# A change to a kernel

A Trainium2 kernel in raw Bass. Each change is traced through the code before it is run; then its result is given, and at the end why.

## The inputs

From the reference program:

~~~python
D_MODEL = 1024
BATCH = 1
SEQ = 256
DEPTH = 2
DEC_BATCH = 8
DEC_SEQ = 16
PAST_LEN = 128
CHUNK = 64
N_META = 16
MIX_WIDTH = D_MODEL
ATTN_WIDTH = MIX_WIDTH // 2
POOL_WIDTH = MIX_WIDTH - ATTN_WIDTH
HEAD_DIM = 64
N_HEADS = ATTN_WIDTH // (2 * HEAD_DIM)
POOL_WINDOWS = (2, 4, 8, 16)
N_POOL_GROUPS = len(POOL_WINDOWS)
POOL_GROUP_WIDTH = POOL_WIDTH // N_POOL_GROUPS
POOL_STATE = max(POOL_WINDOWS) - 1
IN_COLS = 3 * ATTN_WIDTH + POOL_WIDTH
N_EXPERTS = 16
N_EXPERT_GROUPS = 4
EXPERTS_PER_GROUP = N_EXPERTS // N_EXPERT_GROUPS
TOP_K = 2
D_EXPERT = D_MODEL // 2
Q_BLOCK = 128
ALPHA = (2 * DEPTH) ** 0.25
BETA = (8 * DEPTH) ** -0.25
LN_EPS = 1e-5
kernel_name = 'hybrid_stream_diffattn_pool_grouped_moe'
_drawn_inputs = setup_inputs
def setup_inputs(seed: int = 0) -> dict:
    key = jax.random.key(seed)
    ks = jax.random.split(key, 24)
    f32 = jnp.float32
    def nrm(k, shape, scale):
        return jax.random.normal(k, shape, f32) * scale
    v_col_scale = jnp.ones((IN_COLS,), f32).at[2 * ATTN_WIDTH:3 * ATTN_WIDTH].set(BETA)
    return {
        'x_prompt': nrm(ks[0], (BATCH, SEQ, D_MODEL), 1.0),
        'x_sample': nrm(ks[1], (DEC_BATCH, DEC_SEQ, D_MODEL), 1.0),
        'cache_k': nrm(ks[2], (DEPTH, DEC_BATCH, PAST_LEN, N_HEADS, 2 * HEAD_DIM), 1.0),
        'cache_v': nrm(ks[3], (DEPTH, DEC_BATCH, PAST_LEN, N_HEADS, 2 * HEAD_DIM), BETA),
        'state_pool': nrm(ks[4], (DEPTH, DEC_BATCH, POOL_STATE, POOL_WIDTH), 1.0),
        'meta_tokens': nrm(ks[5], (N_META, D_MODEL), 1.0),
        'ln_in_g': 1.0 + nrm(ks[6], (D_MODEL,), 0.05),
        'ln_in_b': nrm(ks[7], (D_MODEL,), 0.02),
        'w_in': nrm(ks[8], (DEPTH, D_MODEL, IN_COLS), D_MODEL ** -0.5) * v_col_scale,
        'lambda_qk': nrm(ks[9], (DEPTH, 4, HEAD_DIM), 0.1),
        'subln_w': 1.0 + nrm(ks[10], (DEPTH, 2 * HEAD_DIM), 0.05),
        'w_pool': nrm(ks[11], (DEPTH, N_POOL_GROUPS, POOL_GROUP_WIDTH, POOL_GROUP_WIDTH), POOL_GROUP_WIDTH ** -0.5),
        'pool_scale': 1.0 + nrm(ks[12], (DEPTH, POOL_WIDTH), 0.1),
        'w_out': nrm(ks[13], (DEPTH, MIX_WIDTH, D_MODEL), MIX_WIDTH ** -0.5 * BETA),
        'ln1_g': 1.0 + nrm(ks[14], (DEPTH, D_MODEL), 0.05),
        'ln1_b': nrm(ks[15], (DEPTH, D_MODEL), 0.02),
        'router_w': nrm(ks[16], (D_MODEL, N_EXPERTS), D_MODEL ** -0.5),
        'router_b': nrm(ks[17], (N_EXPERTS,), 0.01),
        'w_gate': nrm(ks[18], (DEPTH, N_EXPERTS, D_MODEL, D_EXPERT), D_MODEL ** -0.5),
        'w_up': nrm(ks[19], (DEPTH, N_EXPERTS, D_MODEL, D_EXPERT), D_MODEL ** -0.5),
        'w_down': nrm(ks[20], (DEPTH, N_EXPERTS, D_EXPERT, D_MODEL), D_EXPERT ** -0.5 * BETA),
        'ln2_g': 1.0 + nrm(ks[21], (DEPTH, D_MODEL), 0.05),
        'ln2_b': nrm(ks[22], (DEPTH, D_MODEL), 0.02),
    }
def setup_inputs(seed=0):
    import zlib
    import numpy as np
    out = dict(_drawn_inputs(seed))
    spreads = {}
    factors = {}
    for name, (base, spread) in spreads.items():
        noise = np.random.default_rng([zlib.crc32(name.encode()), seed]).standard_normal(out[name].shape)
        drawn = base * np.exp(spread * noise) if base else spread * noise
        out[name] = __import__('jax').numpy.asarray(drawn.astype(out[name].dtype))
    for name, factor in factors.items():
        out[name] = (out[name] * factor).astype(out[name].dtype)
    return out
~~~

## The kernel

This version passes the check below. Parts that the changes do not touch are left out, as marked.

~~~python
from contextlib import ExitStack
import numpy as np
import concourse.bass as bass
from concourse import mybir
F32 = mybir.dt.float32
F32R = mybir.dt.float32r
I32 = mybir.dt.int32
U32 = mybir.dt.uint32
ALU = mybir.AluOpType
ACT = mybir.ActivationFunctionType
X = mybir.AxisListType.X
DEPTH, D, NMETA, SEQ, DB, DS, PAST = 2, 1024, 16, 256, 8, 16, 128
P = 128
KT = D // P
HEADS, HD = 4, 64
AW = HEADS * 2 * HD
NTOK = NMETA + SEQ + DB * DS
TC = [16, 144, 272, 0]
TN = [128, 128, 128, 16]
DEC = TC[2]
NE, NG, EPG = 16, 4, 4
# ... lines 22 to 30 left out
NEG = -1e30
# ... lines 32 to 37 left out
C_ID, C_LN, C_HALF, C_EARLY = 0, 128, 128 + 16 * NORMS, 130 + 16 * NORMS
C_TRI = C_EARLY
C_ONE, C_D1, C_D0, C_DD, C_DM = C_TRI + 128, C_TRI + 256, C_TRI + 528, C_TRI + 672, C_TRI + 928
C_IOTA = C_TRI + 1056
C_PG, C_ROW, C_POOL = (C_IOTA + n for n in (128, 132, 148))
C_SUB, C_SCALE, C_RW, C_RB, C_END = (C_POOL + n for n in (64, 66, 74, 202, 218))
# ... lines 44 to 65 left out
    for col, first, n in ((C_D1, 128, 272), (C_D0, 0, 144)):
# ... lines 67 to 86 left out
def tiles_of(l):
    return range(4) if l + 1 < DEPTH else range(3)
# ... lines 89 to 126 left out
def program(nc, t, o):
    ctx = ExitStack()
    with ctx:
        start = {}
        def sb(name, shape, dt=F32):
            out = ctx.enter_context(nc.sbuf_tensor(name, shape, dt))
            start[name] = nc.sbuf_base - 4 * int(np.prod(shape[1:]))
            return out
# ... lines 135 to 138 left out
        PS = ctx.enter_context(nc.psum_tensor("PS", [P, 8, 512], F32))
        ring = sb("ring", [P, SLOTS, CH])
        H = sb("H", [P, 4, D])
        FT = sb("FT", [P, KT, NTOK])
        QK = sb("QK", [P, 2 * HEADS * NTOK])
        CT = sb("CT", [P, C_END - 0])
        M = sb("M", [P, 7216])
        N = sb("N", [P, 4885])
# ... lines 147 to 151 left out
        stats = sb("stats", [P, 4, 16])
# ... lines 153 to 155 left out
        ident, tri, ones = (CT[:, c:c + P] for c in (C_ID, C_TRI, C_ONE))
# ... lines 157 to 180 left out
        hot = [N[:, 1300 + 512 * k:1812 + 512 * k].rearrange("p (t s) -> p t s", t=4) for k in range(2)]
        vals = N[:, 2324:2708].rearrange("p (t k n) -> p t k n", t=4, k=2)
        place = N[:, 2708:2716].rearrange("p (t k) -> p t k", t=4)
        mask = N[:, 2716:2780].rearrange("p (t e) -> p t e", t=4)
        oh = N[:, 272:400].rearrange("p (t k e) -> p t k e", t=4, k=2)
        ex = [N[:, 172 + 16 * i:188 + 16 * i] for i in range(4)]
        wide_p = N[:, 236:268].rearrange("p (k e) -> p k e", k=2)
        pick_p, psum_p = N[:, 268:270], N[:, 270:271]
        sel, t0, wide2 = N[:, 32:48], N[:, 48:64], N[:, 64:96].rearrange("p (k e) -> p k e", k=2)
        pairs6 = N[:, 96:120].rearrange("p (g n) -> p g n", g=NG)
        score, tied, pen = N[:, 120:124], N[:, 124:128], N[:, 128:132]
        top8, e12 = N[:, 132:140], N[:, 140:142]
        negmax, esum = N[:, 142:146], N[:, 146:150]
# ... lines 194 to 201 stand in the diff
        rw = CT[:, C_RW:C_RW + KT * NE].rearrange("p (k e) -> p k e", k=KT)
        rb_ = CT[:, C_RB:C_RB + NE]
        xg = [M[:, 1024 * i:1024 * i + 1024] for i in range(2)]
        x_hi = [rounded(f"x_hi{i}", "M", 2048 + 1024 * i, 1024) for i in range(2)]
        x_lo = [rounded("x_lo0", "N", 3840, 1024), rounded("x_lo1", "DD", 0, 1024)]
        w_hi = [rounded(f"w_hi{i}", buf, at, SUB) for i, (buf, at) in
                enumerate((("QK", 0), ("N", 2816), ("QK", SUB), ("QK", 2 * SUB)))]
# ... lines 209 to 211 left out
        FTlo = rounded("FTlo", "FT", 0, KT * NTOK)[:, :].rearrange("p (k n) -> p k n", k=KT)
        wo_hi = [rounded(f"wo_hi{i}", "ring", s * CH, CH)[:, :].rearrange("p (k n) -> p k n", k=KT)
                 for i, s in enumerate((1, 4))]
# ... lines 215 to 261 left out
        xo_hi, xo_lo, wo_hi_done, wo_lo_done = sem("xo_hi"), sem("xo_lo"), sem("wo_hi_done"), sem("wo_lo_done")
# ... lines 263 to 265 left out
        op_ps, res_done = sem("op_ps"), sem("res_done")
        xs_out = sem("xs_out")
        lg_ps, lg_max, ex_done, mask_done, rank_ps, rank_read = (
            sem("lg_ps"), sem("lg_max"), sem("ex_done"), sem("mask_done"), sem("rank_ps"), sem("rank_read"))
        hot_done, idx_in, idx_ps, idx_ready, routed = (
            sem("hot_done"), sem("idx_in"), sem("idx_ps"), sem("idx_ready"), sem("routed"))
# ... lines 272 to 290 left out
        seat0_done, shared = sem("seat0_done"), sem("shared")
# ... lines 292 to 333 left out
        def xo_rows(k, j):
            c = slice(TC[j], TC[j] + TN[j])
            lo = OTlo[:, k, c] if k < HEADS else D4lo[:, k - HEADS, c]
            return (XOq if k < 2 and TN[j] == P else XOhi)[:, k, c], lo
        def out_bank(n):
            return (0, 2, 0, 6)[n]
# ... lines 340 to 352 stand in the diff
        DVE_TURNS = 4
        def sum_count(l, n):
            return sum(len(order(LN2[m])) for m in range(l)) + n + 1
# ... lines 356 to 361 left out
        def turn_rows(n, half, rows):
# ... lines 363 to 370 left out
        def _(sp):
# ... lines 372 to 427 left out
            for l in range(DEPTH):
# ... lines 429 to 431 left out
                for s in (1, 3, 2) if l > 0 else range(4):
                    load_in(l, s, more if l > 0 else 0, rb)
                    if l == 0 and s == 0:
# ... lines 435 to 439 left out
                        sp.dma_start(CT[:, C_EARLY:C_END], t["table"][:, C_EARLY:C_END]).then_inc(consts_in, 16)
                for half, s in enumerate(OUT_SLOT):
                    sp.wait_ge(proj_ps, 16 * l + 1 + max(POS[4 * s + c] for c in range(4)))
                    load(s, t["w_out"][l, :, 512 * half:512 * half + 512].rearrange("(k p) n -> p k n", p=P))
                    if l == 0:
                        if half == 0:
                            sp.wait_ge(zeros_set, 1)
                        sp.dma_start(ys[half][0:768, :].rearrange("(a p) n -> p a n", p=64),
                                     zeros.unsqueeze(1).broadcast_to([64, 12, D])).then_inc(ys_zero, 16)
# ... lines 449 to 470 left out
        def _(pe):
# ... lines 472 to 485 left out
            def turn_sum(l, n):
                q = LN1[l]
                j = order(q)[n]
                pe.wait_ge(res_done, 4 * l + n + 1)
                pe.wait_ge(hx_dve, TURNED[q] + n)
                pe.wait_ge(hx_act, TURNED[q] + n)
                for ks in (range(DVE_TURNS), range(DVE_TURNS, KT)):
                    for k in ks:
                        bank, at = turned_at(q, n, k)
                        mm = pe.transpose(PS[:, bank, at:at + TN[j]], H[0:TN[j], j, k * P:(k + 1) * P],
                                          ident[0:TN[j], 0:TN[j]])
                    mm.then_inc(hx_ps, 1)
# ... lines 498 to 505 left out
                                      H[0:TN[j], j, k * P:(k + 1) * P], ident[0:TN[j], 0:TN[j]])
                mm.then_inc(h_turned, 1)
            def logits(l, n):
# ... lines 509 to 518 stand in the diff
                tiles = order(LN1[l])
# ... lines 520 to 534 stand in the diff
                j = tiles[n]
                if wide:
                    pe.wait_ge(shared, 4 * l + n + 1)
                c = slice(0, (3 if wide else 2) * NE)
                for k in range(2):
                    mm = pe.matmul(PS[:, bank, c], hot[k][0:TN[j], j, :], vals[0:TN[j], j, k, c],
                                   start=(n == 0 and k == 0), stop=(n == len(tiles) - 1 and k == 1),
                                   skip_group_check=True)
# ... lines 543 to 554 stand in the diff
                    e, n = emptied(l, i - 2)
                    pe.wait_ge(task_act if e == "act" else task_dve, n)
                return 4 + i % 2
# ... lines 558 to 714 left out
            def out_part(l, n, ks, halves=(0, 1), first=False, last=False):
                j = order(LN1[l])[n]
                for k in ks:
                    hi, lo = xo_rows(k, j)
                    for half in halves:
                        out = PS[0:TN[j], out_bank(n) + half, :]
                        w, low = (a[:, k % 2, :] for a in wo(half, k // 2)[1:])
                        pe.matmul(out, hi, w, start=(first and k == ks[0]), stop=False)
                        pe.matmul(out, hi, low, start=False, stop=False)
                        mm = pe.matmul(out, lo, w, start=False, stop=(last and k == ks[-1]))
                if last:
                    mm.then_inc(op_ps, 1)
            def out_early(l, j):
                if j == 11:
                    pe.wait_ge(proj_sb, 16 * (l + 1))
                    pe.wait_ge(xo_lo, xo_count(l, "heads01"))
                    pe.wait_ge(wo_lo_done, wo_count(l, 1, 0))
                    out_part(l, 0, (0, 1), first=True)
                if j == 12:
                    pe.wait_ge(wo_lo_done, wo_count(l, 1, 3))
                    for g in range(3):
                        pe.wait_ge(xo_lo, xo_count(l, f"pool{g}"))
                        out_part(l, 0, (4 + g,))
                if j == 13:
                    pe.wait_ge(score_max, BASE[l] + len(UNITS[l]))
                    out_part(l, 1, (0, 1), halves=(0,), first=True)
                    pe.wait_ge(xo_lo, xo_count(l, "pool3"))
                    out_part(l, 0, (7,))
                if j == 14:
                    pe.wait_ge(xo_lo, xo_count(l, "head2"))
                    pe.wait_ge(wo_lo_done, wo_count(l, 1, 1))
                    out_part(l, 0, (2,))
            def attention(l, rb):
# ... lines 748 to 770 left out
                pe.wait_ge(xo_lo, xo_count(l, "frames0"))
# ... lines 772 to 774 left out
            def out_proj(l):
                tiles = order(LN1[l])
                out_part(l, 1, (0, 1), halves=(1,), first=True)
                out_part(l, 1, (4, 5))
                pe.wait_ge(o_scaled, BASE[l] + 12)
                o_turned(l, 11)
                turn_sum(l, 0)
                out_part(l, 1, (6, 7))
                if l == 0:
                    o_turned(l, 12)
# ... lines 785 to 790 stand in the diff
                    out_part(l, n, (4, 5, 6), first=True)
                    turn_sum(l, n - 1)
                    rank(l, n - 2)
                    out_part(l, n, (7,))
                    logits(l, n - 1)
                    out_part(l, n, (0, 1))
                    out_part(l, n, (2, 3), last=True)
            def first_x(l, n):
                tiles = order(LN1[l])
                j = tiles[n]
                pe.wait_ge(h_done, ln_count(LN1[l], n))
# ... lines 802 to 809 left out
            def keys_turned(l, heads):
                pe.wait_ge(res_done, 4 * l + len(order(LN1[l])) - 1)
                for h in heads:
                    if h >= 1:
                        pe.wait_ge(k_kept, HEADS * l + h)
                    bank = key_bank(l)
                    for x in range(4):
                        mm = pe.transpose(PS[0:TN[x], bank, x * P:(x + 1) * P], kT[:, h, TC[x]:TC[x] + TN[x]], ident)
                    mm.then_inc(k_turned, 1)
            def route(l):
# ... lines 820 to 835 stand in the diff
                keys_turned(l, (3,))
# ... lines 837 to 844 stand in the diff
                    gathered = PAIRS * (rb + r) + i + 1
                    pe.wait_ge(xg_in[par], 16 * (gathered - l - 1 if par == 0 else gathered))
                    if not (isinstance(i, int) and i == 0 and par == 0):
# ... lines 848 to 1011 left out
            for l in range(DEPTH):
# ... lines 1013 to 1019 left out
                with pe.If(more > 0):
                    pe.wait_ge(sum_kept[l], len(tiles_of(l)))
                    with pe.Fori(1, R) as r:
# ... lines 1023 to 1025 left out
                        mm.then_inc(idx_ps, 1)
# ... lines 1027 to 1032 left out
        def _(dve):
            steps = [0]
            def did(ins):
                steps[0] += 1
                ins.then_inc(dve_step, 1)
                return steps[0]
            def after(n):
                dve.wait_ge(dve_step, n)
            def then(ins):
                after(did(ins))
            def ln_front(q, j):
# ... lines 1044 to 1049 left out
                dve.tensor_scalar(st[:, 14:15], st[:, 13:14], EPS, None, ALU.add).then_inc(ln_var, 1)
            def ln_z(n):
                j = order(0)[n]
                rows = TN[j]
# ... lines 1054 to 1065 left out
            def ln_h_shift(q, n, src, gained_at):
                j = order(q)[n]
                after(gained_at)
                dve.scalar_tensor_tensor(H[0:TN[j], j, :], src, stats[0:TN[j], j, 15:16], gb[0:TN[j], 1, :], ALU.mult,
                                         ALU.add).then_inc(h_done, 1)
# ... lines 1071 to 1088 left out
            def router_gained(l):
                q = LN1[l]
                for out, c in ((rwg, C_LN + 16 * q), (rwb, C_LN + 16 * q + KT)):
                    last = did(dve.tensor_tensor(out[:, :, :], rw, CT[:, c:c + KT].unsqueeze(2).broadcast_to([P, KT, NE]),
                                                 ALU.mult))
                after(last)
                for k, x in enumerate((rwg, rwb)):
                    last = did(dve.tensor_reduce(rw_sum[:, k, :], x[:, :, :].rearrange("p k e -> p e k"), X, ALU.add))
                after(last)
                dve.sem_inc(rw_gained, 1)
            def offsets(l, n):
                j = order(LN1[l])[n]
                p = slice(0, TN[j])
# ... lines 1102 to 1108 stand in the diff
                c = slice(TC[j], TC[j] + TN[j])
                dve.wait_ge(ft_hi, n + 1)
                dve.tensor_tensor(FTlo[:, :, c], FT[:, :, c], FThi[:, :, c].bitcast(F32), ALU.subtract
                                  ).then_inc(ft_lo[0], 1)
            def w_split(l, n):
                w, lo = w_chunk(CHUNK_ORDER[n])
                dve.wait_ge(wp_hi_done, 16 * l + n + 1)
                dve.tensor_tensor(lo, w, wp(n).bitcast(F32), ALU.subtract).then_inc(wp_lo_done, 1)
            def wo_split(l, half, quarter):
                w, hi, lo = wo(half, quarter)
                dve.wait_ge(wo_hi_done, wo_count(l, half, quarter))
                dve.tensor_tensor(lo, w, hi.bitcast(F32), ALU.subtract).then_inc(wo_lo_done, 1)
            def front(l, i):
# ... lines 1122 to 1127 left out
                if kind == "meta":
# ... lines 1129 to 1133 left out
                    dve.tensor_tensor(xm, xm, mx.unsqueeze(2).broadcast_to([NMETA, 8, NMETA]),
                                      ALU.subtract).then_inc(score_max, 1)
# ... lines 1136 to 1188 left out
            def o_scale(l, i):
                dve.wait_ge(rs_done, BASE[l] + i + 1)
                if UNITS[l][i][0] == "meta":
# ... lines 1192 to 1195 left out
                    after(c)
# ... lines 1197 to 1203 left out
            def qz_filled(l, h):
                dve.wait_ge(proj_sb, 16 * l + POS[chunk_of(Q_, h)] + 1)
                q = qT[:, h, DEC:NTOK].rearrange("p (c o t) -> p c o t", o=2, t=DS)
# ... lines 1207 to 1213 stand in the diff
                dve.wait_ge(lg_ps, 4 * l + n + 1)
                after(offset_at)
# ... lines 1216 to 1223 stand in the diff
                s4 = sel[p].rearrange("p (g e) -> p g e", g=NG)
                c = did(dve.tensor_tensor(pairs6[p, :, 0:3], s4[:, :, 0:3], s4[:, :, 1:4], ALU.add))
                c = did(dve.tensor_tensor(pairs6[p, :, 3:5], s4[:, :, 0:2], s4[:, :, 2:4], ALU.add))
                c = did(dve.tensor_tensor(pairs6[p, :, 5:6], s4[:, :, 0:1], s4[:, :, 3:4], ALU.add))
                after(c)
                then(dve.tensor_reduce(score[p], pairs6[p], X, ALU.max))
                then(dve.tensor_reduce(best[p, 0:1], score[p], X, ALU.max))
                then(dve.scalar_tensor_tensor(tied[p], score[p], best[p, 0:1], CT[p, C_PG:C_PG + NG], ALU.is_ge,
                                              ALU.mult))
                then(dve.tensor_reduce(first[p, 0:1], tied[p], X, ALU.max))
                then(dve.tensor_scalar(pen[p], tied[p], first[p, 0:1], NEG, ALU.not_equal, ALU.mult))
                then(dve.tensor_tensor(t0[p].rearrange("p (g e) -> p g e", g=NG), s4,
                                       pen[p].unsqueeze(2).broadcast_to([TN[j], NG, EPG]), ALU.add))
                then(dve.max(top8[p], t0[p]))
                then(dve.max_index(where8[p], top8[p], t0[p]))
                then(dve.tensor_copy(e12[p], where8[p, 0:2]))
                then(dve.tensor_tensor(oh[p, j], CT[p, C_IOTA:C_IOTA + NE].unsqueeze(1).broadcast_to([TN[j], 2, NE]),
                                       e12[p].unsqueeze(2).broadcast_to([TN[j], 2, NE]), ALU.is_equal))
                dve.tensor_tensor(mask[p, j, :], oh[p, j, 0, :], oh[p, j, 1, :], ALU.add).then_inc(mask_done, 1)
                rows = CT[p, C_ROW + 4 * j:C_ROW + 4 * j + 4].rearrange("p (k h) -> p k h", k=2)
                for h in range(2):
                    then(dve.tensor_tensor(vals[p, j, :, NE * h:NE * h + NE], oh[p, j],
                                           rows[:, :, h:h + 1].broadcast_to([TN[j], 2, NE]), ALU.mult))
            def made_hot(l, n, placed_at):
                j = order(LN1[l])[n]
                p = slice(0, TN[j])
                after(placed_at)
                for k in range(2):
                    last = dve.tensor_scalar(hot[k][p, j, :], CT[p, C_IOTA:C_IOTA + P], place[p, j, k:k + 1], None,
                                             ALU.is_equal)
                last.then_inc(hot_done, 1)
# ... lines 1255 to 1264 stand in the diff
                dve.sem_inc(rank_read, 1)
                placed_at = did(dve.tensor_reduce(place[p, j, :], wide2[p], X, ALU.add))
                if n + 1 == len(order(LN1[l])):
                    made_hot(l, n, placed_at)
                    then(dve.tensor_tensor(counts[p], rank, mask[p, j, :], ALU.add))
                return placed_at
            def index(rb, r, bank):
                dve.wait_ge(idx_ps, rb + r + 1)
                dve.tensor_scalar(idx[:, :, :], PS[:, bank, 0:2 * NE].rearrange("p (k e) -> p k e", k=2), FAR, None,
                                  ALU.add).then_inc(idx_ready, 1)
                return dve.tensor_copy(seat_gate, PS[:, bank, 2 * NE:3 * NE])
            def last_share(l, partial):
                dve.wait_ge(share_ps, l + 1)
                after(partial)
                dve.tensor_tensor(seat_gate, seat_gate, PS[:, 5, 0:NE], ALU.add).then_inc(share_in, 1)
# ... lines 1280 to 1300 left out
            def moe_round(l, rb, r, seated):
# ... lines 1302 to 1315 left out
                def split_up(i, par, n, js):
                    E = 16 * (rb + r) + 2 * i + par
                    for j in js:
                        w, lo = quarter(3 * par + n, j)
                        dve.wait_ge(up_hi, 8 * E + 4 * n + j + 1)
                        dve.tensor_tensor(lo, w, w_hi[j][:, :].bitcast(F32), ALU.subtract).then_inc(up_lo, 1)
# ... lines 1322 to 1344 left out
                def first_rest():
                    dve.wait_ge(end_hi, 3 * l + 1)
                    dve.scalar_tensor_tensor(ob_lo[0][:, :].rearrange("p (b n) -> p b n", b=2), PS[:, 5:7, :],
                                             seat_gate[:, NE - 2:NE - 1],
                                             ob_hi[0][:, :].bitcast(F32).rearrange("p (b n) -> p b n", b=2),
                                             ALU.mult, ALU.subtract).then_inc(o_sb, 1)
                def last_rest(half):
                    c = slice(512 * half, 512 * half + 512)
                    dve.wait_ge(end_hi, 3 * l + 2 + half)
                    dve.scalar_tensor_tensor(ob_lo[1][:, c], PS[:, half, :], seat_gate[:, NE - 1:NE],
                                             ob_hi[1][:, c].bitcast(F32), ALU.mult, ALU.subtract).then_inc(end_lo, 1)
# ... lines 1356 to 1358 left out
                def end_places():
                    groups = [(slice(0, P), slice(0, 3))] + ([(slice(0, NMETA), slice(3, 4))] if l == 0 else [])
                    for p, T in groups:
                        shape = [p.stop, T.stop - T.start, 2, 2]
# ... lines 1363 to 1466 left out
            def shifted(l, n, c):
# ... lines 1468 to 1471 left out
                dve.scalar_tensor_tensor(H[p, j, :], gained_rows[n % 2][p], stats[p, j, 15:16], gb_two[p, 1, :],
                                         ALU.mult, ALU.add).then_inc(h_done, 1)
# ... lines 1474 to 1482 left out
            def other_rounds(l, rb, R):
# ... lines 1484 to 1488 left out
                dve.wait_ge(sum_kept[l], len(tiles_of(l)))
# ... lines 1490 to 1492 left out
                dve.wait_ge(rest_in[l], 32 * len(tiles_of(l)))
                dve.memset(PS[:, :, :], 0.0).then_inc(sum_kept[l], 1)
                dve.wait_ge(sum_kept[l], len(tiles_of(l)) + 1)
# ... lines 1496 to 1562 left out
            for l in range(DEPTH):
# ... lines 1564 to 1567 left out
                for j in range(16):
# ... lines 1569 to 1581 left out
                    if 1 <= j <= units:
                        back(l, j - 1)
                    if j == 4:
# ... lines 1585 to 1590 stand in the diff
                    b = out_bank(n)
                    st = stats[0:rows, j, :]
                    last = n + 1 == len(tiles)
                    c = did(dve.scalar_tensor_tensor(H[0:rows, j, :], H[0:rows, j, :], ALPHA,
                                                     PS[0:rows, b:b + 2, :].rearrange("p k n -> p (k n)"), ALU.mult,
                                                     ALU.add, accum_out=st[:, 13:14] if last else None))
                    after(c)
# ... lines 1598 to 1604 stand in the diff
                    if n == 0 and l == 0:
                        o_scale(l, 12)
                    if n > 0 and n + 1 < len(tiles):
                        gained_at = ln_h_gain(q, n, gained1[n % 2][0:rows])
                        turned_sum(q, n)
                    else:
                        turned_sum(q, n)
                        gained_at = ln_h_gain(q, n, gained1[n % 2][0:rows])
                    dve.wait_ge(ln_rstd, ln_count(q, n))
# ... lines 1614 to 1622 stand in the diff
                done = steps[0]
                if l + 1 < DEPTH:
                    with dve.If(more > 0):
                        other_rounds(l, rb, R)
                    closing(l)
                else:
                    with dve.If(more < 1):
                        closing(l)
                    steps[0] = done
# ... lines 1632 to 1636 left out
        def _(act):
# ... lines 1638 to 1640 left out
            def load_ck(l, h):
# ... lines 1642 to 1645 left out
                act.dma_start(M[:, 0:1024], t["cache_k"][l, h]).then_inc(ck_in, 16)
            def load_cv(l, h):
                if h > 0:
                    act.wait_ge(cv_used, HEADS * l + h)
                act.dma_start(M[:, 1024:2048], t["cache_v"][l, h]).then_inc(cv_in, 16)
# ... lines 1651 to 1666 left out
            def ft_split(q, n):
# ... lines 1668 to 1671 left out
                act.activation(FThi[:, :, c], FT[:, :, c], ACT.Copy).then_inc(ft_hi, 1)
# ... lines 1673 to 1680 left out
            def squared_rows(l, n):
# ... lines 1682 to 1686 left out
                act.activation(square_rows[p], H[p, j, :], ACT.Square, bias=stats[p, j, 13:14], accum_out=stats[p, j, 14:15]).then_inc(ln_var, 1)
            def squared_last(l, j):
                p = slice(0, TN[j])
                act.wait_ge(last_mean, l + 1)
                act.activation(square_rows[p], H[p, j, :], ACT.Square, scale=-1.0, bias=stats[p, j, 12:13],
                               accum_out=stats[p, j, 14:15]).then_inc(ln_var, 1)
# ... lines 1693 to 1757 left out
            def pooled(l, g):
# ... lines 1759 to 1762 left out
                act.activation(D4[:, g, :], PS[:, bank, 0:NTOK], ACT.Copy,
                               scale=CT[:, C_SCALE + 4 * l + g:C_SCALE + 4 * l + g + 1]).then_inc(task_act, 1)
            def exps(l, i):
# ... lines 1766 to 1768 left out
                if kind == "meta":
                    xm = x[0:NMETA].rearrange("p m n -> p (m n)")[:, 0:128]
                    act.activation(xm, xm, ACT.Exp, scale=SCALE).then_inc(exp_done, 1)
# ... lines 1772 to 1774 left out
                for m in range(2):
                    last = act.activation(x[:, m, 0:n], x[:, m, 0:n], ACT.Exp, bias=sm[:, 2 + m:3 + m], scale=SCALE,
                                          accum_out=sm[:, 4 + m:5 + m])
                last.then_inc(exp_done, 1)
            def squared(l, i):
# ... lines 1780 to 1784 left out
                else:
# ... lines 1786 to 1788 left out
                    last = act.activation(squares, PS[:, 6 + i % 2, 0:P], ACT.Square, scale=P ** -0.5,
                                          accum_out=ssq[:, i:i + 1])
# ... lines 1791 to 1958 left out
            act.dma_start(CT[:, 0:C_EARLY], t["table"][:, 0:C_EARLY]).then_inc(early_in, 16)
# ... lines 1960 to 1973 left out
            for l in range(DEPTH):
# ... lines 1975 to 1978 left out
                for m in CHUNKS_AT[-1]:
# ... lines 1980 to 1982 left out
                    if l == 0 and POS[m] == 0:
                        act.wait_ge(lam_sum, DEPTH)
                        act.activation(lam[:, 2:6], lam[:, 2:6], ACT.Exp).then_inc(lam_exp, 1)
# ... lines 1986 to 2030 left out
                load_gb(LN1[l], t["ln1_g"][l], t["ln1_b"][l])
                mixed(l, 11)
                xo_split(l, "decode", ("o", 11))
                last = len(order(LN1[l])) - 1
                for n, j in enumerate(order(LN1[l])):
                    if n == last:
                        squared_last(l, j)
                    turned_sum(LN1[l], n)
                    if n == last:
                        k_rows(l, (0, 1))
# ... lines 2041 to 2050 stand in the diff
                more = act.value_load(more_rounds[0:1, 0:1], min_val=0, max_val=3)
                R = more + 1
                with act.If(more < 1):
# ... lines 2054 to 2064 left out
        def _(pool):
            steps = [0]
            def then(ins):
                steps[0] += 1
                ins.then_inc(pool_step, 1)
                pool.wait_ge(pool_step, steps[0])
# ... lines 2071 to 2090 left out
            def results_added(l):
                pool.wait_ge(h_scaled, l + 1)
                for k in range(2):
                    for j in order(LN2[l]):
                        if k == 1:
                            pool.wait_ge(y_in[j], 32 * l + 16)
                        pool.dma_start(H[0:TN[j], j, :], result_rows(l, k, j), accum_op=ALU.add).then_inc(y_in[j], 16)
            def rest_added(l):
                for k in range(2):
                    for j in tiles_of(l):
                        pool.dma_start(H[0:TN[j], j, :], result_rows(l, k, j), accum_op=ALU.add).then_inc(rest_in[l], 16)
                    pool.wait_ge(rest_in[l], 16 * (k + 1) * len(tiles_of(l)))
# ... lines 2103 to 2120 left out
            def pooling_means(l, g):
# ... lines 2122 to 2129 left out
                pool.tensor_tensor(D4[:, g, DEC:NTOK].rearrange("p (b n) -> p b n", b=DB),
                                   win[:, EXT:EW].rearrange("p (b n) -> p b n", b=DB)[:, :, STATE:STATE + DS],
                                   dec[:, :, STATE:STATE + DS], ALU.subtract).then_inc(d4_done, 1)
            def xo_rest(l, what):
                x, hi, lo = xo(what)
                pool.wait_ge(xo_hi, xo_count(l, what))
                pool.tensor_tensor(lo, x, hi.bitcast(F32), ALU.subtract).then_inc(xo_lo, 1)
# ... lines 2137 to 2147 left out
            def share(l, n):
                j = order(LN1[l])[n]
                p = slice(0, TN[j])
                pool.wait_ge(mask_done, 4 * l + n + 1)
                then(pool.tensor_tensor(wide_p[p], oh[p, j], ex[n][p].unsqueeze(1).broadcast_to([TN[j], 2, NE]),
                                        ALU.mult))
                for m in (8, 4, 2):
                    then(pool.tensor_tensor(wide_p[p, :, 0:m], wide_p[p, :, 0:m], wide_p[p, :, m:2 * m],
                                            ALU.add))
                then(pool.tensor_tensor(pick_p[p], wide_p[p, :, 0], wide_p[p, :, 1], ALU.add))
                then(pool.tensor_tensor(psum_p[p], pick_p[p, 0:1], pick_p[p, 1:2], ALU.add))
                then(pool.tensor_tensor(psum_p[p], psum_p[p], half[p, 0:1], ALU.pow))
                then(pool.tensor_tensor(psum_p[p], psum_p[p], psum_p[p], ALU.mult))
                then(pool.tensor_tensor(gates[p, j, :], pick_p[p], psum_p[p].broadcast_to([TN[j], 2]), ALU.mult))
                pool.tensor_tensor(vals[p, j, :, 2 * NE:3 * NE], oh[p, j], gates[p, j, :].unsqueeze(2).broadcast_to([TN[j], 2, NE]),
                                   ALU.mult).then_inc(shared, 1)
            def rows_out(l, n):
                j = order(LN1[l])[n]
                pool.wait_ge(h_done, ln_count(LN1[l], n))
                pool.dma_start(xs[P * j:P * j + TN[j], :], H[0:TN[j], j, :]).then_inc(xs_out, 16)
# ... lines 2168 to 2208 left out
            for l in range(DEPTH):
# ... lines 2210 to 2236 left out
                tiles = order(LN1[l])
                for n in range(len(tiles)):
                    ln_power(LN1[l], n)
                    if n == 0:
                        if l == 0:
# ... lines 2242 to 2252 stand in the diff
                moe_round(l, rb, 0, True)
                pool.wait_ge(routed, l + 1)
                more = pool.value_load(more_rounds[0:1, 0:1], min_val=0, max_val=3)
                R = more + 1
                done = steps[0]
                with pool.If(more < 1):
                    for n in range(len(tiles_of(l))):
                        row_power(l, n)
                steps[0] = done
                with pool.Else():
                    for j in tiles_of(l):
                        pool.wait_ge(y_in[j], 32 * (l + 1))
                    pool.dma_start(ys[l][0:768, :].rearrange("(a p) n -> p a n", p=64),
                                   zeros.unsqueeze(1).broadcast_to([64, 12, D])).then_inc(ys_again[l], 16)
# ... lines 2267 to 2306 left out
    for name, shape in _OUTS:
# ... lines 2308 to 2311 left out
~~~

## The check

Each version is built for the chip and then run in the instruction-level simulator with its race detector on. The run must end, and the outputs must be finite and agree with the reference within bounds. A version can fail by a data race, a semaphore race, a deadlock, NaN or inf, wrong values, a read of memory that it has not written, or a refusal by the build. The simulator fills memory that was never written with NaN and refuses most reads of bytes that still belong to an earlier tile.

## Change 1, to the kernel above

~~~diff
--- before.py
+++ after.py
@@ -194,8 +194,17 @@
         rcp, best, first, pick, psum, total = (N[:, 150 + 2 * i:152 + 2 * i] for i in range(6))
         many = N[:, 162:166]
         counts = N[:, 0:16]
+        TWO = slice(1, 4, 2)
+        lgt2, sel2, t2, offset2 = (M[:, c:c + 32].rearrange("p (t e) -> p t e", t=2) for c in (3648, 3680, 3712, 3744))
+        pairs2 = M[:, 3776:3824].rearrange("p (g n) -> p g n", g=2 * NG)
+        score2, tied2, pen2 = (M[:, c:c + 8].rearrange("p (t g) -> p t g", t=2) for c in (3824, 3832, 3840))
+        top2 = M[:, 3848:3864].rearrange("p (t n) -> p t n", t=2)
+        rcp2, best2, first2 = M[:, 3864:3866], M[:, 3866:3868], M[:, 3868:3870]
+        e12_2 = M[:, 3870:3874].rearrange("p (t k) -> p t k", t=2)
+        ex2 = N[:, 188:220].rearrange("p (t e) -> p t e", t=2)
         seat0 = N[:, 788:1300].rearrange("p (t s) -> p t s", t=4)
         where8 = sb("where8", [P, 8], U32)
+        where2 = sb("where2", [P, 2, 8], U32)
         rwg, rwb = sb("rwg", [P, KT, NE]), sb("rwb", [P, KT, NE])
         rw_sum, rw_all = sb("rw_sum", [P, 2, NE]), sb("rw_all", [P, 2, NE])
         offset, lgt, mean_rstd = sb("offset", [P, NE]), sb("lgt", [P, NE]), sb("mean_rstd", [P, 4])
@@ -340,13 +349,19 @@
         def xo_count(l, what):
             return len(XO) * l + list(XO).index(what) + 1
         def order(q):
-            return (0, 1, 3, 2) if q == 0 else tuple(tiles_of((q - 1) // 2))
+            return (0, 1, 3, 2) if q <= 1 else tuple(tiles_of((q - 1) // 2))
         def ln_count(q, n):
             return sum(len(order(p)) for p in range(q)) + n + 1
         def key_bank(l):
             return 6 * (len(order(LN1[l])) % 2)
         def rank_bank(l, n):
             return 4 if n + 1 == len(order(LN1[l])) else 5
+        def two(l, n):
+            return l == 0 and n in (1, 2)
+        def logit_at(l, n):
+            return NE if l == 0 and n == 2 else 0
+        def rank_at(l, n):
+            return 64 + logit_at(l, n)
         LN1 = [1, 3]
         LN2 = [2, 4]
         TURNED = [0, 4, 8, 8]
@@ -509,10 +524,11 @@
                 j, q = order(LN1[l])[n], LN1[l]
                 pe.wait_ge(hx_dve, TURNED[q] + n + 1)
                 pe.wait_ge(hx_act, TURNED[q] + n + 1)
-                if n >= 1:
+                if n >= 1 and logit_at(l, n) == 0:
                     pe.wait_ge(ex_done, 4 * l + n)
+                c = logit_at(l, n)
                 for k in range(KT):
-                    mm = pe.matmul(PS[0:TN[j], 4, 0:NE], FT[:, k, TC[j]:TC[j] + TN[j]], rwg[:, k, :], start=(k == 0),
+                    mm = pe.matmul(PS[0:TN[j], 4, c:c + NE], FT[:, k, TC[j]:TC[j] + TN[j]], rwg[:, k, :], start=(k == 0),
                                    stop=(k == KT - 1))
                 mm.then_inc(lg_ps, 1)
             def rank(l, n):
@@ -520,15 +536,16 @@
                 j = tiles[n]
                 bank = rank_bank(l, n)
                 pe.wait_ge(ex_done, 4 * l + n + 1)
-                if n >= 1:
+                c = slice(rank_at(l, n), rank_at(l, n) + NE)
+                if n >= 1 and logit_at(l, n) == 0:
                     pe.wait_ge(rank_read, 4 * l + n)
                 pe.wait_ge(mask_done, 4 * l + n)
                 for m in range(n):
                     i = tiles[m]
-                    pe.matmul(PS[0:TN[j], bank, 64:64 + NE], ones[0:TN[i], 0:TN[j]], mask[0:TN[i], i, :], start=(m == 0),
+                    pe.matmul(PS[0:TN[j], bank, c], ones[0:TN[i], 0:TN[j]], mask[0:TN[i], i, :], start=(m == 0),
                               stop=False)
                 pe.wait_ge(mask_done, 4 * l + n + 1)
-                pe.matmul(PS[0:TN[j], bank, 64:64 + NE], tri[0:TN[j], 0:TN[j]], mask[0:TN[j], j, :], start=(n == 0),
+                pe.matmul(PS[0:TN[j], bank, c], tri[0:TN[j], 0:TN[j]], mask[0:TN[j], j, :], start=(n == 0),
                           stop=True).then_inc(rank_ps, 1)
             def index_part(l, n, bank, wide):
                 tiles = order(LN1[l])
@@ -543,12 +560,12 @@
                 return mm
             def last_share(l):
                 last = len(order(LN1[l])) - 1
-                for n in (last - 1, last):
+                for n in range(1, last + 1):
                     j = order(LN1[l])[n]
                     pe.wait_ge(shared, 4 * l + n + 1)
                     for k in range(2):
                         mm = pe.matmul(PS[:, 5, 0:NE], hot[k][0:TN[j], j, :], vals[0:TN[j], j, k, 2 * NE:3 * NE],
-                                       start=(n < last and k == 0), stop=(n == last and k == 1))
+                                       start=(n == 1 and k == 0), stop=(n == last and k == 1))
                 mm.then_inc(share_ps, 1)
             def task_bank(l, i):
                 if i >= 2:
@@ -785,6 +802,21 @@
                 logits(l, 0)
                 pe.wait_ge(xo_lo, xo_count(l, "frames1"))
                 out_part(l, 1, (2, 3), last=True)
+                if l == 0:
+                    pe.wait_ge(res_done, 4 * l + 1)
+                    pe.wait_ge(xo_lo, xo_count(l, "meta"))
+                    out_part(l, 2, (4, 5, 6), first=True)
+                    turn_sum(l, 1)
+                    rank(l, 0)
+                    out_part(l, 2, (7,))
+                    logits(l, 1)
+                    out_part(l, 2, (0, 1, 2, 3), last=True)
+                    out_part(l, 3, (4, 5, 6), first=True)
+                    turn_sum(l, 2)
+                    out_part(l, 3, (7, 0))
+                    logits(l, 2)
+                    out_part(l, 3, (1, 2, 3), last=True)
+                    return
                 for n in range(2, len(tiles)):
                     pe.wait_ge(res_done, 4 * l + n - 1)
                     pe.wait_ge(xo_lo, xo_count(l, "decode" if n == 2 else "meta"))
@@ -820,16 +852,16 @@
                 last = len(order(LN1[l])) - 1
                 pe.wait_ge(hx_dve, TURNED[LN1[l]] + last)
                 pe.wait_ge(hx_act, TURNED[LN1[l]] + last)
-                rank(l, last - 1)
+                for n in range(1, last):
+                    rank(l, n)
                 first_x(l, 0)
                 turn_sum(l, last)
                 for n in range(1, last - 1):
                     first_x(l, n)
                 keys_turned(l, (0,))
                 logits(l, last)
-                pe.wait_ge(hot_done, 4 * l + last - 1)
-                for n in range(last - 1):
-                    index_part(l, n, key_bank(l) + 1, True)
+                pe.wait_ge(hot_done, 4 * l + 1)
+                index_part(l, 0, key_bank(l) + 1, True)
                 keys_turned(l, (1,))
                 keys_turned(l, (2,))
                 first_x(l, last - 1)
@@ -837,8 +869,9 @@
                 rank(l, last)
                 first_x(l, last).then_inc(xt_ps, 1)
                 pe.wait_ge(hot_done, 4 * l + last + 1)
-                index_part(l, last - 1, key_bank(l) + 1, False)
-                index_part(l, last, key_bank(l) + 1, False).then_inc(idx_ps, 1)
+                for n in range(1, last + 1):
+                    mm = index_part(l, n, key_bank(l) + 1, False)
+                mm.then_inc(idx_ps, 1)
             def moe_round(l, rb, r, seated):
                 def turn_x(i, par):
                     E = 16 * (rb + r) + 2 * i + par
@@ -1102,7 +1135,8 @@
                 if n == 0:
                     dve.wait_ge(rw_in, l + 1)
                 then(dve.tensor_tensor(mean_rstd[p, j:j + 1], stats[p, j, 12:13], stats[p, j, 15:16], ALU.mult))
-                return did(dve.scalar_tensor_tensor(offset[p], rw_all[p, 0, :], mean_rstd[p, j:j + 1], rw_all[p, 1, :],
+                out = offset2[p, n - 1] if two(l, n) else offset[p]
+                return did(dve.scalar_tensor_tensor(out, rw_all[p, 0, :], mean_rstd[p, j:j + 1], rw_all[p, 1, :],
                                                     ALU.mult, ALU.subtract))
             def ft_rest(q, n):
                 j = order(q)[n]
@@ -1207,7 +1241,57 @@
                 for odd in range(2):
                     last = dve.tensor_copy(qz[:, h, :, odd, DS * odd:DS * odd + DS], q[:, :, odd, :])
                 last.then_inc(qz_done, 1)
-            def choose(l, n, offset_at, placed_at):
+            def choose_two(l, offset_at, placed_at):
+                n, tiles = 1, (order(LN1[l])[1], order(LN1[l])[2])
+                dve.wait_ge(lg_ps, 4 * l + 3)
+                after(offset_at)
+                for m, j in enumerate(tiles):
+                    p = slice(0, TN[j])
+                    c = did(dve.scalar_tensor_tensor(lgt2[p, m], PS[p, 4, NE * m:NE * m + NE], stats[p, j, 15:16],
+                                                     offset2[p, m], ALU.mult, ALU.subtract))
+                after(c)
+                dve.tensor_reduce(negmax[:, TWO], lgt2, X, ALU.max, negate=True).then_inc(lg_max, 2)
+                made_hot(l, 0, placed_at)
+                dve.wait_ge(ex_done, 4 * l + 3)
+                then(dve.reciprocal(rcp2, esum[:, TWO]))
+                for m in range(2):
+                    c = did(dve.scalar_tensor_tensor(sel2[:, m], ex2[:, m], rcp2[:, m:m + 1], rb_, ALU.mult, ALU.add))
+                after(c)
+                s8 = sel2.rearrange("p t (g e) -> p (t g) e", g=NG)
+                c = did(dve.tensor_tensor(pairs2[:, :, 0:3], s8[:, :, 0:3], s8[:, :, 1:4], ALU.add))
+                c = did(dve.tensor_tensor(pairs2[:, :, 3:5], s8[:, :, 0:2], s8[:, :, 2:4], ALU.add))
+                c = did(dve.tensor_tensor(pairs2[:, :, 5:6], s8[:, :, 0:1], s8[:, :, 3:4], ALU.add))
+                after(c)
+                then(dve.tensor_reduce(score2.rearrange("p t g -> p (t g)"), pairs2, X, ALU.max))
+                then(dve.tensor_reduce(best2, score2, X, ALU.max))
+                for m in range(2):
+                    c = did(dve.scalar_tensor_tensor(tied2[:, m], score2[:, m], best2[:, m:m + 1], CT[:, C_PG:C_PG + NG],
+                                                     ALU.is_ge, ALU.mult))
+                after(c)
+                then(dve.tensor_reduce(first2, tied2, X, ALU.max))
+                for m in range(2):
+                    c = did(dve.tensor_scalar(pen2[:, m], tied2[:, m], first2[:, m:m + 1], NEG, ALU.not_equal, ALU.mult))
+                after(c)
+                then(dve.tensor_tensor(t2.rearrange("p t (g e) -> p (t g) e", g=NG), s8,
+                                       pen2.rearrange("p t g -> p (t g)").unsqueeze(2).broadcast_to([P, 2 * NG, EPG]),
+                                       ALU.add))
+                for m in range(2):
+                    c = did(dve.max(top2[:, m], t2[:, m]))
+                after(c)
+                for m in range(2):
+                    c = did(dve.max_index(where2[:, m], top2[:, m], t2[:, m]))
+                after(c)
+                then(dve.tensor_copy(e12_2, where2[:, :, 0:2]))
+                shape = [P, 2, 2, NE]
+                iota = CT[:, C_IOTA:C_IOTA + NE].unsqueeze(1).unsqueeze(1).broadcast_to(shape)
+                then(dve.tensor_tensor(oh[:, TWO], iota, e12_2.unsqueeze(3).broadcast_to(shape), ALU.is_equal))
+                dve.tensor_tensor(mask[:, TWO], oh[:, TWO, 0, :], oh[:, TWO, 1, :], ALU.add).then_inc(mask_done, 2)
+                rows = CT[:, C_ROW + 4:C_ROW + 20].rearrange("p (t x) -> p t x", t=2)[:, :, 0:4].rearrange(
+                    "p t (k h) -> p t k h", k=2)
+                for h in range(2):
+                    then(dve.tensor_tensor(vals[:, TWO, :, NE * h:NE * h + NE], oh[:, TWO],
+                                           rows[:, :, :, h:h + 1].broadcast_to(shape), ALU.mult))
+            def choose(l, n, offset_at, placed):
                 j = order(LN1[l])[n]
                 p = slice(0, TN[j])
                 e = ex[n][p]
@@ -1216,8 +1300,8 @@
                 then(dve.scalar_tensor_tensor(lgt[p], PS[p, 4, 0:NE], stats[p, j, 15:16], offset[p], ALU.mult,
                                               ALU.subtract))
                 dve.tensor_reduce(negmax[p, j:j + 1], lgt[p], X, ALU.max, negate=True).then_inc(lg_max, 1)
-                if n >= 1:
-                    made_hot(l, n - 1, placed_at)
+                for m, placed_at in placed:
+                    made_hot(l, m, placed_at)
                 dve.wait_ge(ex_done, 4 * l + n + 1)
                 then(dve.reciprocal(rcp[p, 0:1], esum[p, j:j + 1]))
                 then(dve.scalar_tensor_tensor(sel[p], e, rcp[p, 0:1], rb_[p], ALU.mult, ALU.add))
@@ -1255,10 +1339,12 @@
             def seat(l, n):
                 j = order(LN1[l])[n]
                 p = slice(0, TN[j])
-                rank = PS[p, rank_bank(l, n), 64:64 + NE]
+                rank = PS[p, rank_bank(l, n), rank_at(l, n):rank_at(l, n) + NE]
                 dve.wait_ge(rank_ps, 4 * l + n + 1)
                 dve.tensor_scalar(seat0[p, j, :], CT[p, C_IOTA:C_IOTA + P], rank[:, 0:1], mask[p, j, 0:1],
                                   ALU.is_equal, ALU.mult).then_inc(seat0_done, 1)
+                if two(l, n):
+                    after(steps[0])
                 c = did(dve.tensor_tensor(wide2[p], oh[p, j],
                                           rank.unsqueeze(1).broadcast_to([TN[j], 2, NE]), ALU.mult))
                 after(c)
@@ -1585,6 +1671,7 @@
                         router_gained(l)
                 q = LN1[l]
                 tiles = order(q)
+                placed = []
                 for n, j in enumerate(tiles):
                     rows = TN[j]
                     dve.wait_ge(op_ps, 4 * l + n + 1)
@@ -1598,7 +1685,7 @@
                     dve.sem_inc(res_done, 1)
                     if last:
                         dve.tensor_scalar(st[:, 12:13], st[:, 13:14], 1.0 / D, None, ALU.mult).then_inc(last_mean, 1)
-                        placed_at = seat(l, n - 1)
+                        placed = [(m, seat(l, m)) for m in range(1, n)]
                         dve.wait_ge(last_mean, l + 1)
                     else:
                         ln_front(q, j)
@@ -1614,9 +1701,17 @@
                     dve.wait_ge(hx_ps, 2 * (TURNED[q] + n) + 2)
                     ln_h_shift(q, n, gained1[n % 2][0:rows], gained_at)
                     offset_at = offsets(l, n)
-                    if not last:
-                        placed_at = seat(l, n - 1) if n >= 1 else 0
-                    choose(l, n, offset_at, placed_at)
+                    if n == 1:
+                        placed = [(0, seat(l, 0))]
+                    if n == 1 and l == 0:
+                        dve.memset(lgt2, 0.0)
+                        dve.memset(ex2, 1.0)
+                        then(dve.memset(esum[:, TWO], 1.0))
+                    if two(l, n):
+                        if n == 2:
+                            choose_two(l, offset_at, placed[0][1])
+                    else:
+                        choose(l, n, offset_at, placed)
                 seat(l, len(tiles) - 1)
                 more = moe_round(l, rb, 0, True)
                 R = more + 1
@@ -2041,10 +2136,14 @@
                     if l == 0 and n == 0:
                         mixed(l, 12)
                         xo_split(l, "meta", ("o", 12))
-                    p = slice(0, TN[j])
-                    act.wait_ge(lg_max, 4 * l + n + 1)
-                    act.activation(ex[n][p], lgt[p], ACT.Exp, bias=negmax[p, j:j + 1],
-                                   accum_out=esum[p, j:j + 1]).then_inc(ex_done, 1)
+                    if l == 0 and n == 1:
+                        continue
+                    for m in (1, 2) if l == 0 and n == 2 else (n,):
+                        i = order(LN1[l])[m]
+                        p = slice(0, TN[i])
+                        act.wait_ge(lg_max, 4 * l + n + 1)
+                        act.activation(ex[m][p], lgt2[p, m - 1] if two(l, m) else lgt[p], ACT.Exp,
+                                       bias=negmax[p, i:i + 1], accum_out=esum[p, i:i + 1]).then_inc(ex_done, 1)
                 k_rows(l, (2,))
                 moe_round(l, rb, 0, True)
                 act.wait_ge(routed, l + 1)
@@ -2242,11 +2341,14 @@
                             xo_rest(l, "meta")
                         pool.wait_ge(cv_used, HEADS * (l + 1))
                         pool.memset(M[:, 0:2048], 0.0).then_inc(xg_zero, 1)
-                    if n >= 1:
-                        if n + 1 < len(tiles):
-                            share(l, n - 1)
+                    if n == 1:
+                        share(l, 0)
+                    if 1 <= n < 3:
                         rows_out(l, n - 1)
-                rows_out(l, len(tiles) - 1)
+                for n in range(1, len(tiles) - 2):
+                    share(l, n)
+                for n in range(2, len(tiles)):
+                    rows_out(l, n)
                 share(l, len(tiles) - 2)
                 pool.wait_ge(xg_zero, l + 1)
                 pool.wait_ge(xs_out, 64 * l + 16 * len(tiles_of(l)))
~~~

### Trace

1. The hunks in order.
- Views: `lgt2` to `e12_2` in `M[:, 3648:3874]`, `ex2 = N[:, 188:220]` (that is `ex[1]`, `ex[2]`), new SBUF `where2`.
- `order(1)` becomes `(0, 1, 3, 2)`; helpers `two`, `logit_at`, `rank_at`.
- `logits`, `rank`: bank 4 columns `c:c+NE`, bank 5 columns 64 or 80; the waits on `ex_done` and `rank_read` are dropped for l=0, n=2.
- `last_share` covers n=1..last.
- `out_proj` gets its own l=0 sequence; `route` ranks n=1..last-1 first and moves `index_part` calls to narrow.
- `offsets` writes `offset2`; new `choose_two`; `choose` takes a list; `seat` uses `rank_at`.
- DVE main loop: `placed`, three memsets, `choose_two`.
- ACT: exps of n=1, 2 together. Pool: `share` and `rows_out` reordered.

2. Tiles. For l=0, n=0..3 gives j=0, 1, 3, 2 with rows 128, 128, 16, 128. `TWO = slice(1, 4, 2)` picks j=1 and 3, matching n=1, 2. For l=1, q=3, the order stays (0, 1, 2) and `two` is false.

3. Counts in `choose_two`. `lg_ps` reaches 3 after `logits(0, 2)`. `lg_max` is 1 after n=0, 3 after `then_inc(lg_max, 2)`, and ACT waits `>= 3` for both m=1, 2; n=3 brings 4. `ex_done` runs 1, 2, 3, 4. `mask_done` jumps from 1 to 3, so `rank(0, 1)` waiting for 2 and `rank(0, 2)` waiting for 3 are met by the same increment. The totals per layer stay at 4 for l=0.

4. Bank 4 bits. `logits(0, 2)` with `start=(k == 0)` writes `PS[0:16, 4, 16:32]`. The Trainium skill, PSUM — Partial Sum Buffer, states that a first matmul clears the written-bits of the bank but not the data. The group of `logits(0, 1)` in columns 0:16 is finished by then, so its values survive. DVE reads both only after `lg_ps >= 3`, and `logits(0, 3)` waits `ex_done >= 3`, which follows those reads through `lg_max`.

5. Are the full-partition reads of the 16-row tile written? `lgt2`, `ex2` and `esum[:, TWO]` are memset at n=1 on all 128 partitions; later writes cover `p` only. So rows 16..127 of m=1 hold 0, 1 and 1, and `sel2` is finite there. `offset2[p, m]` is read over `p` only. ACT's use of `ex[1]` follows the memset through `then(...)` on the third memset and `lg_max`. `rows` reads `CT[:, C_ROW+4:C_ROW+20]`, taking columns 4:8 and 12:16 of the row table, inside it. Whether `M[:, 3648:3874]` holds live data under another name at that time is decided by lines left out; the printed `x_hi[1]` (3072..4096) is a MoE buffer used later.

6. Removed `rank_read` wait in `rank(0, 2)`. In `route(0)` the PE order is `rank(0, 1)` (waits `ex_done >= 2`, `rank_read >= 1`, `mask_done >= 2`), then `rank(0, 2)` with no `rank_read` wait. `rank(0, 1)` writes `PS[0:128, 5, 64:80]` and raises `rank_ps` to 2. `rank(0, 2)` writes `PS[0:16, 5, 80:96]` in three matmuls and raises it to 3.

7. Who reads bank 5 meanwhile? At n=3, DVE runs `placed = [(m, seat(l, m)) for m in range(1, n)]`. `seat(0, 1)` waits `rank_ps >= 2` and then reads `rank[:, 0:1]` and `rank` from `PS[0:128, 5, 64:80]`. It comes after `dve.wait_ge(op_ps, 4)` and the residual add; `op_ps` reaches 4 at the end of `out_proj`, before both ranks. Does anything hold `seat(0, 1)` until `rank(0, 2)` has completed? It waits only for 2, not 3. Does anything hold `rank(0, 2)` until `seat(0, 1)` has read? Its waits are `ex_done >= 3`, `mask_done >= 2` and `>= 3`, all raised in `choose_two`, before `seat(0, 1)` on DVE. Neither direction is ordered. Both touch bank 5, partitions 0..15, quadrant 0. The same PSUM page states that a TensorE write and a VectorE read in one bank and quadrant collide even at different columns, and that PSUM is to be guarded by bank, not address. The columns 64:80 and 80:96 are disjoint, so the conflict is one of bank, not of bytes. In the code before, `pe.wait_ge(rank_read, 4 * l + n)` gave this order for every n.

8. Later users of bank 5. `rank(0, 3)` uses bank 4 and waits `rank_read >= 3`. `last_share` writes bank 5 after `rank(0, 3)` in PE order, hence after seats 1 and 2 have read. Closed by that wait.

9. `seat` and `wide2`. `seat(0, 1)` ends with a reduce reading `wide2`; `seat(0, 2)` rewrites it after `after(steps[0])`, which covers that reduce. `choose(0, 3)` calls `made_hot` for m=1, 2; `hot_done` runs 1 (in `choose_two`), 2, 3, then 4 in `seat(0, 3)`. PE waits 1 and 4. For l=1: `placed=[(0, ..)]` at n=1, `[(1, ..)]` at n=2, giving 5, 6, 7 against waits 5 and 7.

10. Removed wait for banks in the l=0 `out_proj`. `out_part(l, 2)` on banks 0, 1 waits `res_done >= 1`. `out_part(l, 3)` on banks 6, 7 has no `res_done` wait, but it follows `turn_sum(l, 1)`, which waits `res_done >= 2`, the value the old loop asked for. The `xo_lo` wait for "meta" replaces both "decode" and "meta"; on Pool `xo_rest(l, "meta")` is under `n == 0`, and the place of "decode" in `XO` is left out. ACT issues `xo_split` of "decode" before "meta".

11. Deadlock. `choose_two` needs `logits(0, 2)`, which needs `turned_sum(q, 2)`, issued before it on DVE and on ACT. ACT skips its exp at n=1, so it reaches `turned_sum` for n=2 unblocked. `seat(0, 0)` at n=1 needs `rank(0, 0)`, placed after `turn_sum(l, 1)`. Pool: `ln_power(3)` now comes before `share(0, 1)`; `share(0, 1)` needs `mask_done >= 2`, raised earlier. `shared` counts n=0 to 1, n=1 to 2, n=2 to 3. `rows_out` runs n=0, 1 in the loop, then 2, 3 (l=1: 0, 1, then 2), each once. `share(0, 1)` reads `ex[1]`, not rewritten later in the layer. No cycle appears.

12. Index sums. The wide part now covers n=0 only, and `last_share` adds gates for n=1..last into bank 5 columns 0:16, so each tile's gate is counted once. Operands of the new DVE ops are SBUF with at most one PSUM tensor input; 4-D patterns of shape [P, 2, 2, 16] appear in `oh[:, TWO]`.

13. Weighing. Counts, initial writes and ordering on bank 4 close. The pair in step 7, `rank(0, 2)` writing bank 5 against `seat(0, 1)` reading bank 5 in quadrant 0, has no semaphore in either direction on the printed lines, and it comes in layer 0. The uncertainty is whether the detector judges by bank and timing or by bytes; by bytes the version would pass. The forecast is a PSUM bank conflict reported as a data race.

Verdict before the run: it fails with a data race (chance of passing: 42 in 100).

### Result

The version failed with a data race.

~~~text
PsumBankConflict: PSUM bank conflict (core 0): DVE READ(PS) and the earlier PE WRITE(PS) both use PSUM bank 5, partitions 0-31, and nothing orders them: the earlier instruction is PE instruction #923 and engine DVE is only synchronized with PE instructions through #920.
Prior Instruction I-1879 :  PE Matmult wait:S[mask_done]>=3 out=[dt.float32@PS_set+2640:[[4096, 16], [1, 16]]] in=[dt.float32@N_set+2764:[[4885, 16], [1, 16]], dt.float32@CT_set+194:[[1616, 16], [1, 16]]] start_tensor_calc=False stop_tensor_calc=True tile_size=(32, 32) tile_position=(0, 0)  update:S[rank_ps]++1
Current Instruction I-7574 : DVE TensorScalarPtr wait:S[rank_ps]>=2 out=[dt.float32@N_set+916:[[4885, 128], [1, 128]]] in=[dt.float32@CT_set+1250:[[1616, 128], [1, 128]], dt.float32@PS_set+2624:[[4096, 128], [1, 1]], dt.float32@N_set+2732:[[4885, 128], [1, 1]]] op0=AluOpType.is_equal reverse0=False op1=AluOpType.mult reverse1=False apply_transpose=False is_tensor_scalar_addr=False is_scalar_tensor_tensor=False is_tensor_tensor_scan=False negate_second_output=False  update:S[seat0_done]++1
~~~

## Trying a fix

Step 7 found this fault. PE #923, waiting for `mask_done` 3 and writing `PS` at 2640, is `rank(0, 2)`'s last matmul; the DVE read at 2624 is `seat(0, 1)`. Its `rank_ps` wait of 2 orders PE only through #920, so it must count 3.

~~~diff
--- before.py
+++ after.py
@@ -1341,5 +1341,5 @@
                 p = slice(0, TN[j])
                 rank = PS[p, rank_bank(l, n), rank_at(l, n):rank_at(l, n) + NE]
-                dve.wait_ge(rank_ps, 4 * l + n + 1)
+                dve.wait_ge(rank_ps, 4 * l + (3 if two(l, n) else n + 1))
                 dve.tensor_scalar(seat0[p, j, :], CT[p, C_IOTA:C_IOTA + P], rank[:, 0:1], mask[p, j, 0:1],
                                   ALU.is_equal, ALU.mult).then_inc(seat0_done, 1)
~~~

With `rank_ps` at 3, all three matmuls of `rank(0, 2)` have finished before `seat(0, 1)` reads bank 5. They need only `ex_done` 3 and `mask_done` 3, raised before that seat, so no cycle arises, and `rank(0, 3)` still waits for `rank_read` 3. Counts and layer 1 are unchanged. The remaining risk is a fault hidden behind this one, chiefly the reuse of `M[:, 3648:3874]` or the reordered Pool work. Chance of passing: 82 in 100.

The patched version passed the check.

The run confirms that the longer wait removes the reported pair; the patched version was not run on a chip. It cures the fault and gives up the overlap of `seat(0, 1)` with `rank(0, 2)`. The forecast's "They need only `ex_done` 3 and `mask_done` 3" is false: PE first waits for `hx_dve` and `hx_act` at 7 and `rank_read` at 1. Restoring the `rank_read` wait in `rank(0, 2)` would be another place, untried.

## Why change 1 failed

The deciding rule is in the Trainium skill, PSUM — Partial Sum Buffer: a TensorE write and a VectorE read in one bank and quadrant collide at any columns. By that page, an overlap on a chip raises the collision error and can corrupt the read (not run). Before the change, `pe.wait_ge(rank_read, 4 * l + n)` held each `rank` with n >= 1 until the previous `seat` had read.

The trace in hindsight. Step 7 decided it. Two slips there: "all raised in `choose_two`" is false for `ex_done`, which ACT's activations raise and `choose_two` waits on; "gave this order for every n" holds for n >= 1 only. The message settles step 13's doubt: for these two engines' accesses to PSUM, the checker judges by bank and quadrant, not bytes. Steps 5 and 10 rested on left-out lines (earlier users of `M[:, 3648:3874]`, the order of `XO`), and step 8 on the unprinted call of PE's `last_share`; the patched version leaves these unchanged and passes in the simulator.

To carry over. When a change moves a matmul output to other columns of the same PSUM bank and drops a wait on that ground, check that every VectorE or ScalarE access to that bank and quadrant is still ordered by a semaphore against every matmul writing it.
